# A change to a kernel

A Trainium2 kernel in Tile. Each change is traced through the code before it is run; then its result is given, and at the end why.

## The inputs

From the reference program:

~~~python
D_MODEL = 1024
BATCH = 1
SEQ = 512
DEPTH = 2
HEAD_DIM = 64
ROPE_DIM = HEAD_DIM // 4
ROPE_THETA = 500000.0
NORM_EPS = 1e-6
NEG_INF = -1e30
FORCE_SCORE = 1e6
MOBA_HEADS = D_MODEL // (2 * HEAD_DIM)
MOBA_BLOCK = 256
MOBA_TOPK = 3
MOBA_QCHUNK = 32
DIFF_HEADS = D_MODEL // (4 * HEAD_DIM)
DIFF_VDIM = 2 * HEAD_DIM
DIFF_QCHUNK = 128
MOBA_W = MOBA_HEADS * HEAD_DIM
DIFF_QK_W = DIFF_HEADS * 2 * HEAD_DIM
DIFF_V_W = DIFF_HEADS * DIFF_VDIM
EVEN_IN = 3 * MOBA_W + 2 * DIFF_QK_W + DIFF_V_W
EVEN_MIX = MOBA_W + DIFF_V_W
NSA_HEADS = D_MODEL // HEAD_DIM
NSA_GROUP = 4
NSA_KV_HEADS = NSA_HEADS // NSA_GROUP
CMP_BLOCK = 32
CMP_STRIDE = 16
CMP_HIDDEN = 256
SLC_BLOCK = 64
SLC_TOPN = 16
WINDOW = 512
NSA_QCHUNK = 16
NSA_Q_W = NSA_HEADS * HEAD_DIM
NSA_KV_W = NSA_KV_HEADS * HEAD_DIM
ODD_IN = NSA_Q_W + 6 * NSA_KV_W + 3 * NSA_HEADS
ODD_MIX = NSA_Q_W
MOE_GROUPS = 4
MOE_PER_GROUP = 4
MOE_EXPERTS = MOE_GROUPS * MOE_PER_GROUP
MOE_TOPK = 2
MOE_FF = 256
def setup_inputs(seed: int = 0) -> dict:
    key = jax.random.key(seed)
    ks = jax.random.split(key, 28)
    D = D_MODEL
    def nrm(k, shape, std):
        return jax.random.normal(k, shape, jnp.float32) * std
    return {
        'x': nrm(ks[0], (BATCH, SEQ, D), 1.0),
        'c': nrm(ks[1], (BATCH, D), 1.0),
        'norm1_g': 1.0 + nrm(ks[2], (DEPTH, D), 0.02),
        'norm2_g': 1.0 + nrm(ks[3], (DEPTH, D), 0.02),
        'final_g': 1.0 + nrm(ks[4], (D,), 0.02),
        'ada_w': nrm(ks[5], (DEPTH, D, 6 * D), 0.5 * D ** -0.5),
        'ada_b': nrm(ks[6], (DEPTH, 6 * D), 0.02),
        'ev_w_in': nrm(ks[7], (N_EVEN, D, EVEN_IN), D ** -0.5),
        'ev_w_out': nrm(ks[8], (N_EVEN, EVEN_MIX, D), EVEN_MIX ** -0.5),
        'ev_lambda': nrm(ks[9], (N_EVEN, 4, HEAD_DIM), 0.1),
        'ev_subln_g': 1.0 + nrm(ks[10], (N_EVEN, DIFF_VDIM), 0.02),
        'od_w_in': nrm(ks[11], (N_ODD, D, ODD_IN), D ** -0.5),
        'od_w_out': nrm(ks[12], (N_ODD, ODD_MIX, D), ODD_MIX ** -0.5),
        'od_cmp_pos': nrm(ks[13], (N_ODD, 2, CMP_BLOCK, HEAD_DIM), 0.1),
        'od_cmp_w1': nrm(ks[14], (N_ODD, 2, CMP_BLOCK * HEAD_DIM, CMP_HIDDEN), (CMP_BLOCK * HEAD_DIM) ** -0.5),
        'od_cmp_b1': nrm(ks[15], (N_ODD, 2, CMP_HIDDEN), 0.01),
        'od_cmp_w2': nrm(ks[16], (N_ODD, 2, CMP_HIDDEN, HEAD_DIM), CMP_HIDDEN ** -0.5),
        'od_cmp_b2': nrm(ks[17], (N_ODD, 2, HEAD_DIM), 0.01),
        'moe_wg': nrm(ks[18], (DEPTH, D, MOE_GROUPS), D ** -0.5),
        'moe_bg': nrm(ks[19], (DEPTH, MOE_GROUPS), 0.01),
        'moe_we': nrm(ks[20], (DEPTH, D, MOE_EXPERTS), D ** -0.5),
        'moe_be': nrm(ks[21], (DEPTH, MOE_EXPERTS), 0.01),
        'moe_w_gate': nrm(ks[22], (DEPTH, MOE_EXPERTS, D, MOE_FF), D ** -0.5),
        'moe_w_up': nrm(ks[23], (DEPTH, MOE_EXPERTS, D, MOE_FF), D ** -0.5),
        'moe_w_down': nrm(ks[24], (DEPTH, MOE_EXPERTS, MOE_FF, D), MOE_FF ** -0.5),
    }
def setup_inputs(seed=0):
    import zlib
    import numpy as np
    out = dict(_drawn_inputs(seed))
    spreads = {}
    factors = {'norm1_g': 8.0,
     'norm2_g': 3.867,
     'final_g': 8.384,
     'ev_lambda': 8.0,
     'ev_subln_g': 8.0,
     'od_cmp_pos': 5.939,
     'od_cmp_b1': 8.0,
     'od_cmp_b2': 26.249,
     'moe_bg': 7.323,
     'moe_be': 8.0}
    for name, (base, spread) in spreads.items():
        noise = np.random.default_rng([zlib.crc32(name.encode()), seed]).standard_normal(out[name].shape)
        drawn = base * np.exp(spread * noise) if base else spread * noise
        out[name] = jnp.asarray(drawn.astype(out[name].dtype))
    for name, factor in factors.items():
        out[name] = (out[name] * factor).astype(out[name].dtype)
    return out
~~~

## The kernel

This version passes the check below. Parts that the changes do not touch are left out, as marked.

~~~python
import math
from contextlib import ExitStack
import concourse.bass as bass
import concourse.tile as tile
from concourse import mybir
from concourse.masks import make_identity
from concourse._compat import with_exitstack
F32 = mybir.dt.float32
F32R = mybir.dt.float32r
BF = mybir.dt.bfloat16
I32 = mybir.dt.int32
AF = mybir.ActivationFunctionType
ALU = mybir.AluOpType
AX = mybir.AxisListType
D = 1024
S = 512
NT = 4
KC = 8
EPS = 1e-6
NEXP = 16
FF = 256
# ... lines 22 to 27 stand in the diff
    nc = tc.nc
    PSUM = bass.MemoryType.PSUM
    def mkpool(name, side="left"):
        return tc.tile_pool(name=name, bufs=1, side=side, reuse_waits="tile")
    cst = ctx.enter_context(mkpool("cst"))
    wp = ctx.enter_context(mkpool("wp"))
    dr = ctx.enter_context(tc.tile_pool(name="dr", bufs=1, space=bass.MemoryType.DRAM))
    pp = ctx.enter_context(tc.tile_pool(name="pp", bufs=1, space=PSUM))
    def ps(tag, dt=F32):
        return pp.tile([128, 512], dt, name="ps" + tag, tag=tag, bufs={"S": 3, "P": 2, "T": 2, "O": 1}[tag])
# ... lines 38 to 43 stand in the diff
    nc.vector.tensor_copy(identr, ident)
    identb = cst.tile([128, 128], BF, name="identb")
    nc.vector.tensor_copy(identb, ident)
# ... lines 47 to 56 stand in the diff
    ropec = load_const("k_ropec", [128, NT, 16])
    ropes = load_const("k_ropes", [128, NT, 16])
    cmask = load_const("k_cmask", [128, 128], BF)
# ... lines 60 to 63 left out
    cmpmT = load_const("k_cmpmaskT", [128, S], BF)
# ... lines 65 to 67 left out
    ones1 = cst.tile([128, 1], F32, name="ones1")
    nc.gpsimd.memset(ones1, 1.0)
    load = {"a": 0.0, "d": 0.0}
    def cost(a=0.0, d=0.0):
        load["a"] += a
        load["d"] += d
    def evac(o, i, n, which=None):
        ca, cd = n / 1.2 + 60, n / 0.96 + 65
        if which == "a" or (which is None and load["a"] + ca <= load["d"] + cd):
            load["a"] += ca
            nc.scalar.copy(o, i)
        else:
            load["d"] += cd
            nc.vector.tensor_copy(o, i)
    ct = cst.tile([128, KC], F32, name="ct")
    nc.sync.dma_start(ct, A["c"].rearrange("a (p k) -> p (a k)", k=KC))
    ce = cst.tile([128, KC], F32, name="ce")
    nc.scalar.activation(ce, ct, AF.Exp, scale=-1.0)
    nc.vector.tensor_scalar(ce, ce, 1.0, None, op0=ALU.add)
    nc.vector.reciprocal(ce, ce)
    cs = cst.tile([128, KC, 32], F32, name="cs")
    nc.gpsimd.memset(cs, 0.0)
# ... lines 90 to 99 stand in the diff
            v = src.rearrange("(k p) c -> p k c", p=128)
        nc.sync.dma_start(t[:, :, o:o + n], v[:, 4 * q:4 * q + 4, c0:c0 + n])
        return t
    def ada_half(l, part, c, pool, keep=None):
# ... lines 104 to 111 stand in the diff
                                 start=(q == 1), stop=(q == 0), tile_position=(0, 32 * k))
        if keep is not None:
            evac(keep, p[:, :256], 256)
            return
        r = pool.tile([128, 256], F32, name="adap", tag="adap", bufs=1)
        evac(r, p[:, :256], 256)
        nc.sync.dma_start(modp[l][part][:, c * 256:(c + 1) * 256], r[0:128:32, :])
    def ada_cols(l, part, name, pool):
        r = pool.tile([128, 4, 256], F32, name="adak", tag="adak", bufs=2)
        for c in range(4):
            ada_half(l, part, c, pool, keep=r[:, c, :])
        p = ps("O")
# ... lines 124 to 128 left out
        b = wp.tile([128, KC], F32, name="mcb", tag="mcb", bufs=2)
# ... lines 130 to 133 left out
    def mod_col(l, part, name, rows="(p k) -> p k"):
# ... lines 135 to 137 left out
        b = wp.tile([128, KC], F32, name="mcb", tag="mcb", bufs=2)
# ... lines 139 to 143 left out
    def mod_affine(l, sh, sc, g_ap, nm, rows="(p k) -> p k", pool=None):
        g = cst.tile([128, KC], F32, name=f"g{nm}")
        nc.sync.dma_start(g, g_ap.rearrange(rows, k=KC))
# ... lines 147 to 149 left out
    def mod_store(l, part, i):
        o = mod_col(l, part, f"g{l}_{part}")
        nc.sync.dma_start(modg[l][i].rearrange("a (p k) -> p (a k)", k=KC), o)
    def mod_bcast(l, i, pool):
        t = pool.tile([128, D], F32, name=f"gb{i}")
        nc.sync.dma_start(t, modg[l][i].to_broadcast([128, D]))
        return t
    def rstd_of(ms, n, count, eps=None):
        r = wp.tile([128, 4], F32, name="rstd", tag="rstd", bufs=3)
        nh = wp.tile([128, 4], F32, name="nh", tag="nh", bufs=3)
# ... lines 160 to 166 left out
    def normed(xs, ns, junk):
        for i in range(NT):
            ms = wp.tile([128, 1], F32, name="ms", tag="ms", bufs=4)
            nc.scalar.activation(junk, xs[i], AF.Square, accum_out=ms)
            r = rstd_of(ms, 1, D)
            if i % 2:
                nc.gpsimd.tensor_scalar(ns[i], xs[i], r[:, 0:1], 1.0, op0=ALU.mult, op1=ALU.mult)
            else:
                nc.vector.tensor_scalar(ns[i], xs[i], r[:, 0:1], None, op0=ALU.mult)
    def split(hi, lo, src, n, pool_lo=False):
        nc.scalar.copy(hi, src)
        e = nc.gpsimd if pool_lo else nc.vector
        e.tensor_tensor(lo, src, hi.bitcast(F32), op=ALU.subtract)
        cost(n / 1.2 + 93, 0 if pool_lo else n / 0.96 + 65)
    def feat(ns, s, b, hT=None, hi=None, lo=None, pool=None):
        for k in range(KC):
            t = ps("T")
            for i in range(NT):
                nc.tensor.transpose(t[:, i * 128:(i + 1) * 128], ns[i][:, k::KC], ident)
            if hT is None:
                f = pool.tile([128, S], F32, name="ftmp", tag="raw", bufs=2)
                nc.vector.tensor_scalar(f, t, s[:, k:k + 1], b[:, k:k + 1], op0=ALU.mult, op1=ALU.add)
                split(hi[:, k, :], lo[:, k, :], f, S, pool_lo=(k % 2 == 1))
            elif k % 2:
# ... lines 191 to 204 stand in the diff
                    o += m
                parts.append((w, 0, n))
# ... lines 207 to 232 stand in the diff
            consume(i, banks[i // per][:, ob:ob + n])
            yield
    class Background:
        def __init__(self):
            self.q = []
        def add(self, gen):
            self.q.append(gen)
        def step(self, n=1):
            while n > 0 and self.q:
                try:
                    next(self.q[0])
                    n -= 1
                except StopIteration:
                    self.q.pop(0)
        def flush(self):
            while self.q:
                self.step(100)
    bg = Background()
    def run(gen):
        for _ in gen:
            pass
# ... lines 254 to 261 stand in the diff
            pool = self.pool
            ta = pool.tile([128, 4, 16], F32, name="ra", tag="ra", bufs=2)
            tb = pool.tile([128, 4, 16], F32, name="rb", tag="rb", bufs=2)
            c = ropec[:, i:i + 1, :].to_broadcast([128, nh, 16])
            sn = ropes[:, i:i + 1, :]
            nc.vector.tensor_tensor(ta[:, :nh], raw[:, :, 0:16], c, op=ALU.mult)
            nc.vector.tensor_tensor(tb[:, :nh, 0:8], raw[:, :, 8:16],
                                    sn[:, :, 0:8].to_broadcast([128, nh, 8]), op=ALU.mult)
            nc.vector.tensor_tensor(tb[:, :nh, 8:16], raw[:, :, 0:8],
                                    sn[:, :, 8:16].to_broadcast([128, nh, 8]), op=ALU.mult)
            nc.vector.tensor_tensor(raw[:, :, 0:16], ta[:, :nh], tb[:, :nh], op=ALU.add)
            cost(0, 500)
        def q_tile(self):
            return self.pool.tile([128, 4, S], F32R, name="qT", tag="qT", bufs=2)
        def k_tile(self):
            return self.pool.tile([128, 4, 2, S], F32R, name="kT", tag="kT", bufs=2)
        def q_chunk(self, w, c0, qT):
            pool = self.pool
            def use(i, p):
                raw = pool.tile([128, 4, 64], F32, name="raw", tag="raw", bufs=2)
                nc.scalar.activation(raw, p.rearrange("p (h d) -> p h d", h=4), AF.Copy, scale=0.125)
                cost(300)
                self.rope(raw, i, 4)
                st = pool.tile([128, 4, 128], F32R, name="qst", tag="st", bufs=2)
                split(st[:, :, 0:64], st[:, :, 64:128], raw, 256)
                t = ps("T", F32R)
                for h in range(4):
                    nc.tensor.transpose(t[:, h * 128:(h + 1) * 128], st[:, h, :], identr)
                evac(qT[:, :, i * 128:(i + 1) * 128], t.bitcast(F32).rearrange("p (h t) -> p h t", h=4), 512)
            return self.proj([(w, c0, 256)], use)
        def k_chunk(self, w, c0, kT):
            pool = self.pool
            def use(i, p):
                raw = pool.tile([128, 4, 64], F32, name="raw", tag="raw", bufs=2)
                evac(raw, p.rearrange("p (h d) -> p h d", h=4), 256)
                self.rope(raw, i, 4)
                st = pool.tile([128, 4, 192], F32R, name="kst", tag="st", bufs=2)
                split(st[:, :, 0:64], st[:, :, 64:128], raw, 256)
                evac(st[:, :, 128:192], st[:, :, 0:64].bitcast(F32), 256)
                for v in range(2):
                    t = ps("T", F32R)
                    for h in range(4):
                        nc.tensor.transpose(t[:, h * 128:(h + 1) * 128], st[:, h, 64 * v:64 * v + 128], identr)
                    evac(kT[:, :, v, i * 128:(i + 1) * 128], t.bitcast(F32).rearrange("p (h t) -> p h t", h=4), 512)
            return self.proj([(w, c0, 256)], use)
        def v_chunk(self, w, c0, v, o):
            return self.proj([(w, c0, 256)], lambda i, p: evac(v[:, i, o:o + 256], p, 256))
        def scores(self, qh, kh):
            pool = self.pool
            sm = pool.tile([128, NT], F32, name="sm", tag="sm", bufs=6)
            P = []
# ... lines 313 to 315 left out
                    bank = ps("S")
# ... lines 317 to 323 left out
                e = pool.tile([128, n], F32, name="P", tag=f"P{i}", bufs=4)
# ... lines 325 to 331 left out
        def transposed(self, P):
            pool = self.pool
            w = [512, 384, 384]
            pt = [pool.tile([128, w[b]], F32, name="PT", tag=f"PT{b}", bufs=2) for b in range(3)]
            loc = [(0, 0), (1, 0), (2, 0), (2, 256)]
            for b, js in enumerate(((0,), (1,), (2, 3))):
                t = ps("T")
                for j in js:
                    for i in range(j, NT):
                        o = loc[j][1] + (i - j) * 128
                        nc.tensor.transpose(t[:, o:o + 128], P[i][:, j * 128:(j + 1) * 128], ident)
                evac(pt[b], t[:, :w[b]], w[b])
            return [pt[loc[j][0]][:, loc[j][1]:loc[j][1] + (4 - j) * 128] for j in range(4)]
        def pv(self, o, heads, v, start, stop):
            for j in range(4):
                for r0, (PT, c0) in zip((0, 64), heads):
                    nc.tensor.matmul(o[r0:r0 + 64, j * 128:512], v[:, j, c0:c0 + 64], PT[j],
                                     start=(start and j == 0), stop=(stop and j == 3), tile_position=(0, r0))
    def alloc_o(pool):
        t = [pool.tile([128, 2, S], F32, name="oT", tag="nrm", bufs=4) for _ in range(4)]
        return [t[k // 2][:, k % 2, :] for k in range(8)]
    def even_attn(l, bp, ns, s1, b1, ada):
        with mkpool(f"at{l}") as pool:
            at = Attn(pool)
            feat(ns, s1, b1, hi=at.hi, lo=at.lo, pool=pool)
            oT = alloc_o(bp)
            w = A["ev_w_in"][0]
            lam4 = pool.tile([128, 256], F32, name="lam4", tag="raw", bufs=2)
            nc.sync.dma_start(lam4, A["ev_lambda"].rearrange("a b c -> a (b c)").to_broadcast([128, 256]))
            l4 = lam4.rearrange("p (b c) -> p b c", b=4)
            lpr = pool.tile([128, 2, 64], F32, name="lpr", tag="raw", bufs=2)
# ... lines 363 to 367 left out
            nc.vector.tensor_tensor(nlam, ls[:, 1:2], ls[:, 0:1], op=ALU.subtract)
            nc.vector.tensor_scalar(nlam, nlam, -LAMBDA_INIT, None, op0=ALU.add)
# ... lines 370 to 378 stand in the diff
                    bg.step(per)
# ... lines 380 to 392 stand in the diff
                P1, sm1 = at.scores(qT[:, 2 * hd + 1], kT[:, 2 * hd + 1])
                bg.step(2 * per)
                nc.vector.reciprocal(sm1, sm1)
                nc.vector.scalar_tensor_tensor(sm1, sm1, nlam, sm0, op0=ALU.mult, op1=ALU.mult)
                e0 = pool.tile([128, NT], F32, name="e0", tag="e0", bufs=2)
                nc.vector.scalar_tensor_tensor(e0, sm0, EPS, sm0, op0=ALU.mult, op1=ALU.mult)
# ... lines 399 to 411 stand in the diff
                for i in range(NT):
                    nc.scalar.activation(ob[:, i, :], o[:, i * 128:(i + 1) * 128], AF.Square,
                                         accum_out=ms[:, i:i + 1])
                r = rstd_of(ms, NT, 128, e0)
                for i in range(NT):
                    nc.vector.tensor_scalar(ob[:, i, :], o[:, i * 128:(i + 1) * 128], r[:, i:i + 1], None,
                                            op0=ALU.mult)
                cost(1000, 800)
                t = ps("T")
                for i in range(NT):
# ... lines 422 to 481 stand in the diff
            feat(ns, s1, b1, hi=at.hi, lo=at.lo, pool=pool)
            w = A["od_w_in"][0]
# ... lines 484 to 491 left out
            craw = pool.tile([128, NT, 8, 2, 64], F32, name="craw", tag="kT", bufs=2)
            blk2 = pool.tile([128, 2, 16, 4, 32], F32, name="blk2", tag="kT", bufs=2)
            hr = bp.tile([128, 2, 4, 4, 32], F32, name="hr", tag="nrm", bufs=4)
            def use_c(a):
                def use(i, p):
                    raw = craw[:, i, 4 * a:4 * a + 4]
                    v = p.rearrange("p (h d) -> p h d", h=4)
                    evac(raw[:, :, 0, :], v, 256)
                    if a == 0:
                        at.rope(raw[:, :, 0, :], i, 4)
# ... lines 502 to 508 stand in the diff
                pt = ps("O")
                nc.tensor.transpose(pt[:, 0:16], posr.rearrange("l h d -> l (h d)"), ident[:16, :16])
# ... lines 511 to 514 left out
                for g in range(4):
                    t = ps("T")
# ... lines 517 to 519 left out
                    for hf in range(2):
                        r0 = 64 * hf
                        nc.vector.tensor_tensor(
                            blk[r0:r0 + 64, :, g, 0:31],
                            t[r0:r0 + 64, 16 * hf:16 * hf + 496].rearrange("p (n l) -> p l n", l=16),
                            pos[r0:r0 + 64, :, None].to_broadcast([64, 16, 31]), op=ALU.add)
                        cost(0, 600)
# ... lines 527 to 533 stand in the diff
                        for li in range(4):
                            lp = 4 * q + li
                            nc.tensor.matmul(hid[:, fo * 128:(fo + 1) * 128], wt[:, li, fo::2],
                                             blk[:, lp].rearrange("p g n -> p (g n)"),
                                             start=(lp == 0 and fo == 0), stop=(lp == 15),
                                             skip_group_check=True)
                b1c = small([128, 2], "b1c")
                nc.sync.dma_start(b1c, A["od_cmp_b1"][0, a].rearrange("(p o) -> p o", o=2))
                hx = small([128, 2, 128], "hx")
                for fo in range(2):
                    nc.scalar.activation(hx[:, fo], hid[:, fo * 128:(fo + 1) * 128], AF.Identity,
                                         bias=b1c[:, fo:fo + 1])
                ht = small([128, 2, 128], "ht")
                nc.vector.tensor_tensor(ht, hx, hx, op=ALU.mult)
                nc.vector.tensor_scalar(ht, ht, 0.044715, 1.0, op0=ALU.mult, op1=ALU.add)
                nc.vector.tensor_tensor(ht, ht, hx, op=ALU.mult)
                nc.scalar.activation(ht, ht, AF.Tanh, scale=math.sqrt(2.0 / math.pi))
                nc.vector.scalar_tensor_tensor(ht, ht, 1.0, hx, op0=ALU.add, op1=ALU.mult)
                nc.vector.tensor_scalar(ht, ht, 0.5, None, op0=ALU.mult)
                if a == 0:
                    w2 = small([128, 2, 2, 64], "w2")
# ... lines 555 to 558 left out
                    kc = ps("O")
# ... lines 560 to 566 left out
                else:
                    w2 = small([128, 2, 2, 64], "w2")
# ... lines 569 to 575 left out
                        vc = ps("O")
# ... lines 577 to 588 left out
            oT = alloc_o(bp)
            ksT, kwT = at.k_tile(), at.k_tile()
            def use_vw(i, p):
                evac(vw[:, i, :], p[:, :256], 256)
                nc.scalar.activation(gt[:, i, :], p[:, 256:304], AF.Exp, scale=-1.0)
            run(at.proj([(w, cvw, 256), (w, cgl, 48)], use_vw))
            run(at.k_chunk(w, cks, ksT))
            run(at.k_chunk(w, ckw, kwT))
            nc.vector.tensor_scalar(gt, gt, 1.0, None, op0=ALU.add)
            nc.vector.reciprocal(gt, gt)
            nc.vector.tensor_tensor(g3[:, :, :, 0], g3[:, :, :, 0], zmask[:, :, None].to_broadcast([128, NT, 16]),
                                    op=ALU.mult)
            def cmp_probs(g, qT):
                st = ps("S")
                nc.tensor.matmul(st, identb, cmpmT, start=True, stop=False, skip_group_check=True)
                for v in range(2):
                    for h in range(4):
# ... lines 606 to 612 stand in the diff
                    nc.tensor.transpose(sc[:, i * 128:(i + 1) * 128], ss[:, i * 128:(i + 1) * 128], ident)
# ... lines 614 to 620 stand in the diff
                nc.vector.reciprocal(cm, cm)
                c4 = cm.rearrange("p (i h) -> p i h", i=NT)
                nc.vector.tensor_tensor(c4, c4, g3[:, :, 4 * g:4 * g + 4, 0], op=ALU.mult)
                nc.gpsimd.tensor_tensor(pc, pc, cm[:, :, None].to_broadcast([128, 16, 32]), op=ALU.mult)
                cost(500, 2000)
                t = ps("T")
# ... lines 627 to 633 stand in the diff
            def finish_last(*next_pair):
                if pend:
                    g, h0, b, heads, v, pcT = pend.pop()
                    if b == 0:
# ... lines 638 to 644 stand in the diff
                            r0 = 64 * (h % 2)
                            nc.tensor.matmul(o[r0:r0 + 64, :], cmpV[g][:, h, :], pcT, start=False, stop=True,
                                             tile_position=(0, r0))
                        evac(oT[(g * 4 + h0) // 2], o, 512)
# ... lines 649 to 662 stand in the diff
                            heads.append(P)
                        finish_last(g, h0, b, heads, v, pcT)
            qT = at.q_tile()
            run(at.q_chunk(w, 0, qT))
# ... lines 667 to 694 stand in the diff
                         for n in ("moe_w_gate", "moe_w_up", "moe_w_down"))
        gu = pool.tile([128, 2, KC, FF], F32, name="gu", tag="gu", bufs=4)
        dn = pool.tile([128, 2, D], F32, name="dn", tag="dn", bufs=3)
# ... lines 698 to 701 left out
    def moe(l, mp, x, proj):
        s2, b2 = mod_affine(l, 3, 4, A["norm2_g"][l], f"m{l}")
        nD = dr.tile([S, D], F32, name=f"nD{l}")
        yD = dr.tile([2 * S, D], F32, name=f"yD{l}")
        W = {}
        def weights(e):
            if e not in W and e < NEXP:
                W[e] = expert_weights(mp, l, e)
            return W.get(e)
        def route_weights():
            sn, bn = mod_affine(l, 3, 4, A["norm2_g"][l], f"n{l}", "(k p) -> p k")
# ... lines 713 to 719 left out
            p = ps("O")
# ... lines 721 to 729 left out
        lp = ps("S")
        def rt(c):
# ... lines 732 to 744 left out
        with mkpool(f"moe{l}", "right") as fp:
# ... lines 746 to 752 left out
            ns = [sm([128, D], f"n2_{i}") for i in range(NT)]
# ... lines 754 to 759 left out
            lg_ps = ps("O")
# ... lines 761 to 791 left out
            rk = ps("O")
# ... lines 793 to 816 left out
            def ffn(j, groups, ix, wcol):
                xT = fp.tile([128, KC, 128], F32, name="xT", tag="xT", bufs=2)
                for kk in range(2):
# ... lines 820 to 823 left out
                    for k4 in range(4):
                        k = kk * 4 + k4
                        if kk:
                            nc.scalar.activation(xT[:, k, :], t[:, k4 * 128:(k4 + 1) * 128], AF.Identity,
                                                 scale=s2[:, k:k + 1], bias=b2[:, k:k + 1])
# ... lines 829 to 831 left out
                hp = ps("S")
# ... lines 833 to 847 left out
                    yp = ps("P")
# ... lines 849 to 862 left out
                    OH[b] = fp.tile([128, NT, 4, CAP], BF, name="oh", tag="oh", bufs=2)
# ... lines 864 to 868 left out
            def place_tile(t):
# ... lines 870 to 872 left out
                lo, hi = {0: (0, 2), 1: (1, 3), 2: (2, 4)}[j]
                of, cd = slots(t, cod)
                tb = ps("O")
# ... lines 876 to 895 left out
            wv, wt = sm([128, NT, NEXP], "wv"), sm([128, NT, NEXP], "wt")
# ... lines 897 to 907 left out
            w2 = sm([128, NT], "w2")
# ... lines 909 to 930 left out
            for t in range(SLOT_TILES):
                b, j = t // 3, t % 3
                lo, hi = {0: (0, 2), 1: (1, 3), 2: (2, 4)}[j]
                of, cd = slots(t, wc)
                tb = ps("O")
# ... lines 936 to 939 left out
                groups = [weights((4 * t + q) // 3) for q in range(4)]
# ... lines 941 to 948 left out
            with tc.If(rv > CAP):
                with tc.For_i(0, NEXP, 1) as e:
                    gu, dn = expert_weights(mp, l, e)
                    for r in range(1, -(-S // CAP)):
                        rr = fp.tile([128, NT, 1], F32, name="rr", tag="rr", bufs=2)
                        nc.vector.tensor_scalar(rr, rm[:, :, bass.ds(e, 1)], -float(CAP * r), None, op0=ALU.add)
                        oh = fp.tile([128, NT, 4, CAP], BF, name="oh", tag="oh", bufs=2)
# ... lines 956 to 958 left out
                        tb = ps("O")
                        for i in range(NT):
                            nc.tensor.matmul(tb[:, 0:4], oh[:, i, 0:2, :].rearrange("p e s -> p (e s)")[:, 0:128],
# ... lines 962 to 966 left out
                        tb = ps("O")
                        for i in range(NT):
                            nc.tensor.matmul(tb[:, 0:3], oh[:, i, 0:2, :].rearrange("p e s -> p (e s)")[:, 0:128],
# ... lines 970 to 974 left out
            for i in range(NT):
                yt = mp.tile([128, 2, D], F32, name="yt", tag="dn", bufs=3)
                nc.sync.dma_start(yt, yD[i * 256:(i + 1) * 256, :].rearrange("(p a) c -> p a c", a=2))
# ... lines 978 to 995 stand in the diff
    ns = [bp.tile([128, D], F32, name="nrm", tag="nrm", bufs=4) for _ in range(NT)]
    with mkpool("ada0") as ap:
        g = cst.tile([128, KC], F32, name="ga0")
        nc.sync.dma_start(g, A["norm1_g"][0].rearrange("(p k) -> p k", k=KC))
# ... lines 1000 to 1023 stand in the diff
        nc.sync.dma_start(fg, A["final_g"].rearrange("(a d) -> a d", a=1).to_broadcast([128, D]))
        ns = [pool.tile([128, D], F32, name=f"fn{i}") for i in range(NT)]
        normed(x, ns, junk)
        for i in range(NT):
            nc.vector.tensor_tensor(ns[i], ns[i], fg, op=ALU.mult)
            nc.sync.dma_start(out[0, i * 128:(i + 1) * 128, :], ns[i])
    ctx_m[1].__exit__(None, None, None)
_INS = ['x', 'c', 'norm1_g', 'norm2_g', 'final_g', 'ada_w', 'ada_b', 'ev_w_in', 'ev_w_out', 'ev_lambda',
        'ev_subln_g', 'od_w_in', 'od_w_out', 'od_cmp_pos', 'od_cmp_w1', 'od_cmp_b1', 'od_cmp_w2',
        'od_cmp_b2', 'moe_wg', 'moe_bg', 'moe_we', 'moe_be', 'moe_w_gate', 'moe_w_up', 'moe_w_down']
def shape_constants():
    import numpy as np
    f = np.float32
    pos = np.arange(S, dtype=f)
# ... lines 1038 to 1088 left out
~~~

## The check

Each version is built for the chip and then run in the instruction-level simulator with its race detector on. The run must end, and the outputs must be finite and agree with the reference within bounds. A version can fail by a data race, a semaphore race, a deadlock, NaN or inf, wrong values, a read of memory that it has not written, or a refusal by the build. The simulator fills memory that was never written with NaN and refuses most reads of bytes that still belong to an earlier tile. Tile gives a tile its slot at its first write; tiles of one tag take their slots in the order in which the code first writes them, while other ready work may be reordered; a deadlock over slots is found when the kernel is built. The race detector takes semaphore waits and drains, with what follows from them, as order. Queue order serves between TensorE's matmuls and transposes, except in the row-tile case below; on another engine it does not order a compute instruction's write after an earlier compute instruction's read, whatever the distance. It also counts as data races, when nothing orders them, two engines on one PSUM bank and 32-partition quadrant, reads included; two matmuls from different row tiles of one tiling mode into one bank and quadrant; and two Pool instructions in which different Q7 cores both read or both write the same 16 partitions, the cores being counted from each operand's start partition. A wait on an engine's compute instruction covers its earlier compute instructions. Most reads of SBUF or PSUM bytes last written under another tensor's name are refused, padding included.

## Change 1, to the kernel above

~~~diff
--- before.py
+++ after.py
@@ -22,6 +22,8 @@
 CAP = 96
 SLOT_TILES = NEXP * CAP // 128
 BIG = 8192.0
+N_ADA = (4, 10, 10)
+WB = 5
 LAMBDA_INIT = 0.8 - 0.6 * math.exp(-0.3 * 0)
 @with_exitstack
 def hybrid_kernel(ctx: ExitStack, tc: tile.TileContext, A: dict, out: bass.AP, dbg=None):
@@ -38,6 +40,7 @@
     def dump(name, ap):
         if dbg is not None and name in dbg:
             nc.sync.dma_start(dbg[name], ap)
+    x = [cst.tile([128, D], F32, name=f"x{i}") for i in range(NT)]
     ident = cst.tile([128, 128], F32, name="ident")
     make_identity(nc, ident)
     identr = cst.tile([128, 128], F32R, name="identr")
@@ -47,10 +50,12 @@
     onesb = cst.tile([128, 128], BF, name="onesb")
     nc.gpsimd.memset(onesb, 1.0)
     def load_const(name, shape, dt=F32):
-        t = cst.tile(shape, F32, name="c_" + name)
+        if dt == F32:
+            t = cst.tile(shape, F32, name="c_" + name)
+            nc.sync.dma_start(t, A[name])
+            return t
+        t = wp.tile([128, 4, 256], F32, name="w", tag="w", bufs=WB).rearrange("p a b -> p (a b)")[:, :shape[1]]
         nc.sync.dma_start(t, A[name])
-        if dt == F32:
-            return t
         b = cst.tile(shape, dt, name="b_" + name)
         nc.vector.tensor_copy(b, t)
         return b
@@ -90,10 +95,9 @@
     nc.vector.tensor_tensor(cs[:, :, 0:1], ct[:, :, None], ce[:, :, None], op=ALU.mult)
     modp = [[dr.tile([4, D], F32, name=f"modp{l}_{p}") for p in range(6)] for l in range(2)]
     modg = [[dr.tile([1, D], F32, name=f"modg{l}_{p}") for p in range(2)] for l in range(2)]
-    xD = dr.tile([S, D], F32, name="xD")
     def raw_piece(src, q, c0, n, o=0, t=None, rows="p"):
         if t is None:
-            t = wp.tile([128, 4, 256], F32, name="w", tag="w", bufs=4)
+            t = wp.tile([128, 4, 256], F32, name="w", tag="w", bufs=WB)
         if rows == "p":
             v = src.rearrange("(p k) c -> p k c", k=KC)
         else:
@@ -104,8 +108,7 @@
         p = ps("S")
         ts = []
         for q in range(2):
-            t = pool.tile([128, 4, 256], F32, name="wa", tag="wa", bufs=2 if l or part > 1 else 4)
-            ts.append(raw_piece(A["ada_w"][l], q, part * D + c * 256, 256, t=t))
+            ts.append(raw_piece(A["ada_w"][l], q, part * D + c * 256, 256))
         for q in (1, 0):
             for k in range(4):
                 nc.tensor.matmul(p[32 * k:32 * k + 32, :256], cs[:, 4 * q + k, :], ts[q][:, k, :],
@@ -191,14 +194,14 @@
                 nc.scalar.activation(hT[:, k, :], t, AF.Identity, scale=s[:, k:k + 1], bias=b[:, k:k + 1])
             else:
                 nc.vector.tensor_scalar(hT[:, k, :], t, s[:, k:k + 1], b[:, k:k + 1], op0=ALU.mult, op1=ALU.add)
-    def product(xh, xl, cols, consume, pool, rows="p", scale=None):
+    def product(xh, xl, cols, consume, pool, rows="p", scale=None, qs=(0, 1)):
         n = sum(c[2] for c in cols)
         per = 2 if n <= 256 else 1
         banks = [ps("P") for _ in range(2)] + [ps("S") for _ in range(NT // per - 2)]
-        for q in range(2):
+        for q in qs:
             parts = []
             if n <= 256:
-                w = wp.tile([128, 4, 256], F32, name="w", tag="w", bufs=4)
+                w = wp.tile([128, 4, 256], F32, name="w", tag="w", bufs=WB)
                 o = 0
                 for src, c0, m in cols:
                     raw_piece(src, q, c0, m, o, w, rows)
@@ -207,26 +210,27 @@
             else:
                 o = 0
                 for src, c0, m in cols:
-                    w = wp.tile([128, 4, 256], F32, name="w", tag="w", bufs=4)
+                    w = wp.tile([128, 4, 256], F32, name="w", tag="w", bufs=WB)
                     raw_piece(src, q, c0, m, 0, w, rows)
                     parts.append((w, o, m))
                     o += m
             for w, o, m in parts:
-                wh = pool.tile([128, 4, 256], F32R, name="wh", tag="wh", bufs=2)
-                wl = pool.tile([128, 4, 256], F32R, name="wl", tag="wl", bufs=2)
                 if scale is not None:
                     nc.gpsimd.tensor_tensor(w, w, scale[:, None, :].to_broadcast([128, 4, 256]), op=ALU.mult)
-                split(wh[:, :, :m], wl[:, :, :m], w[:, :, :m], 4 * m)
                 for k4 in range(4):
-                    k = 4 * q + k4
+                    if k4 % 2 == 0:
+                        wh = pool.tile([128, 2, 256], F32R, name="wh", tag="wh", bufs=2)
+                        wl = pool.tile([128, 2, 256], F32R, name="wl", tag="wl", bufs=2)
+                        split(wh[:, :, :m], wl[:, :, :m], w[:, k4:k4 + 2, :m], 2 * m)
+                    k = 4 * (q - qs[0]) + k4
                     for i in range(NT):
                         tk = slice(i * 128, (i + 1) * 128)
                         ob = (i % per) * 256 + o
                         dst = banks[i // per][:, ob:ob + m]
                         for v, (xx, ww) in enumerate(((xh, wh), (xl, wh), (xh, wl))):
                             first = k == 0 and v == 0 and i % per == 0 and o == 0
-                            nc.tensor.matmul(dst, xx[:, k, tk], ww[:, k4, :m], start=first,
-                                             stop=(k == KC - 1 and v == 2), skip_group_check=True)
+                            nc.tensor.matmul(dst, xx[:, k, tk], ww[:, k4 % 2, :m], start=first,
+                                             stop=(k == 4 * len(qs) - 1 and v == 2), skip_group_check=True)
                     yield
         for i in range(NT):
             ob = (i % per) * 256
@@ -254,8 +258,8 @@
     class Attn:
         def __init__(self, pool):
             self.pool = pool
-            self.hi = pool.tile([128, KC, S], F32R, name="hTh")
-            self.lo = pool.tile([128, KC, S], F32R, name="hTl")
+            self.hi = pool.tile([128, KC, S], F32R, name="hTh", tag="hTh")
+            self.lo = pool.tile([128, KC, S], F32R, name="hTl", tag="hTl")
         def proj(self, cols, consume):
             return product(self.hi, self.lo, cols, consume, self.pool)
         def rope(self, raw, i, nh):
@@ -370,9 +374,13 @@
             sub = pool.tile([128, 1], F32, name="sub")
             nc.sync.dma_start(sub, A["ev_subln_g"].rearrange("a d -> d a"))
             nc.vector.tensor_scalar(sub, sub, 1.0 - LAMBDA_INIT, None, op0=ALU.mult)
-            va = pool.tile([128, NT, 512], F32, name="v", tag="v", bufs=2)
-            vb = pool.tile([128, NT, 512], F32, name="v", tag="v", bufs=2)
-            def moba_pair(hh, qT, kT):
+            pend = []
+            def lag(finish):
+                if pend:
+                    pend.pop()()
+                if finish is not None:
+                    pend.append(finish)
+            def moba_pair(hh, qT, kT, v):
                 heads = []
                 for h in (hh % 4, hh % 4 + 1):
                     P, sm = at.scores(qT[:, h], kT[:, h])
@@ -380,13 +388,15 @@
                     nc.vector.reciprocal(sm, sm)
                     at.normalise(P, sm)
                     heads.append(P)
-                heads = [(at.transposed(P), (hh + h) * 64) for h, P in enumerate(heads)]
-                bg.step(2 * per)
-                o = ps("O")
-                at.pv(o, heads, va, True, True)
-                evac(oT[hh // 2], o, 512)
-                bg.step(2 * per)
-            def diff_head(hh, qT, kT):
+                def finish():
+                    hs = [(at.transposed(P), (hh % 4 + h) * 64) for h, P in enumerate(heads)]
+                    bg.step(2 * per)
+                    o = ps("O")
+                    at.pv(o, hs, v, True, True)
+                    evac(oT[hh // 2], o, 512)
+                    bg.step(2 * per)
+                lag(finish)
+            def diff_head(hh, qT, kT, v):
                 hd = hh % 2
                 P0, sm0 = at.scores(qT[:, 2 * hd], kT[:, 2 * hd])
                 bg.step(per)
@@ -399,13 +409,15 @@
                 for i in range(NT):
                     nc.vector.scalar_tensor_tensor(P0[i], P1[i], sm1[:, i:i + 1], P0[i], op0=ALU.mult, op1=ALU.add)
                 cost(0, 1600)
+                lag(lambda: diff_finish(hh, v, P0, e0))
+            def diff_finish(hh, v, P0, e0):
                 PT = at.transposed(P0)
                 bg.step(per)
                 o = ps("O")
                 for i in range(NT):
                     for j in range(i + 1):
                         nc.tensor.matmul(o[:, i * 128:(i + 1) * 128], PT[j][:, (i - j) * 128:(i - j + 1) * 128],
-                                         vb[:, j, hh * 128:(hh + 1) * 128], start=(j == 0), stop=(j == i))
+                                         v[:, j, hh % 2 * 128:(hh % 2 + 1) * 128], start=(j == 0), stop=(j == i))
                 bg.step(per)
                 ob = pool.tile([128, NT, 128], F32, name="ob", tag="ob", bufs=1)
                 ms = pool.tile([128, NT], F32, name="obms", tag="obms", bufs=2)
@@ -422,60 +434,38 @@
                     nc.tensor.transpose(t[:, i * 128:(i + 1) * 128], ob[:, i, :], ident)
                 nc.scalar.activation(oT[4 + hh], t, AF.Copy, scale=sub)
                 cost(600)
-            def ada_step(n):
-                for _ in range(n):
-                    if ada:
-                        ada_half(l=ada[0][0], part=ada[0][1], c=ada[0][2], pool=pool)
-                        la, pa, ca = ada.pop(0)
-                        if ca == 3 and pa in (2, 5):
-                            mod_store(la, pa, 0 if pa == 2 else 1)
-                        yield
-            groups = [(0, 512, 1024, va, 0), (256, 768, 1280, va, 256),
-                      (1536, 2048, 2560, vb, 0), (1792, 2304, 2816, vb, 256)]
-            def mixed(gens, n):
-                m = sum(12 for _ in gens)
-                done = i = 0
-                a = ada_step(n)
-                for g in gens:
-                    for _ in g:
-                        i += 1
-                        yield
-                        while done < n and done * m < i * n:
-                            done += 1
-                            next(a, None)
-                            yield
-                for _ in a:
-                    yield
+            groups = [(0, 512, 1024), (256, 768, 1280), (1536, 2048, 2560), (1792, 2304, 2816)]
             def group_proj(gi):
-                cq, ck, cv, v, o = groups[gi]
+                cq, ck, cv = groups[gi]
                 qT, kT = at.q_tile(), at.k_tile()
-                return qT, kT, [at.v_chunk(w, cv, v, o), at.q_chunk(w, cq, qT), at.k_chunk(w, ck, kT)]
-            n_ada = [6, 10, 10, 10, 4]
-            qT, kT, gens = group_proj(0)
-            run(mixed(gens, n_ada[0]))
+                v = pool.tile([128, NT, 256], F32, name="v", tag="v", bufs=2)
+                return (qT, kT, v), [at.v_chunk(w, cv, v, 0), at.q_chunk(w, cq, qT), at.k_chunk(w, ck, kT)]
+            cur, gens = group_proj(0)
+            run(mixed(gens, [ada_units([ada.pop(0)], pool) for _ in range(N_ADA[0])]))
             for gi in range(4):
-                na = n_ada[gi + 1]
                 if gi < 3:
-                    nq, nk, gens = group_proj(gi + 1)
-                    bg.add(mixed(gens, na))
-                    steps = 36 + na
+                    na = N_ADA[gi + 1] if gi < 2 else len(ada)
+                    nxt, gens = group_proj(gi + 1)
+                    bg.add(mixed(gens, [ada_units([ada.pop(0)], pool) for _ in range(na)]))
+                    per = -(-(36 + na) // 12)
                 else:
-                    bg.add(ada_step(1000))
-                    steps = len(ada)
-                per = -(-steps // 12)
+                    bg.add(out_half(l, A["ev_w_out"][0], 0, oT, pool, ("hTh", "hTl")))
+                    per = 3
                 if gi < 2:
                     for h in (0, 2):
-                        moba_pair(4 * gi + h, qT, kT)
+                        moba_pair(4 * gi + h, *cur)
                 else:
                     for h in range(2):
-                        diff_head(2 * (gi - 2) + h, qT, kT)
+                        diff_head(2 * (gi - 2) + h, *cur)
+                if gi == 3:
+                    lag(None)
                 bg.flush()
                 if gi < 3:
-                    qT, kT = nq, nk
+                    cur = nxt
             for k in range(8):
                 dump(f"oT{l}_{k}", oT[k])
         return oT
-    def odd_attn(l, bp, ns):
+    def odd_attn(l, bp, ns, ada):
         s1, b1 = mod_affine(l, 0, 1, A["norm1_g"][l], f"a{l}")
         with mkpool(f"at{l}") as pool:
             at = Attn(pool)
@@ -502,7 +492,8 @@
                     nc.gpsimd.tensor_scalar(raw[:, :, 1, :], raw[:, :, 0, :], 1.0, 1.0, op0=ALU.mult, op1=ALU.mult)
                 return use
             def small(shape, name):
-                return pool.tile(shape, F32, name=name, tag="c_" + name, bufs=1)
+                tag, n = {"posr": ("P0", 4), "hx": ("P2", 4), "ht": ("P2", 4), "w2": ("P3", 4)}.get(name, ("c_" + name, 1))
+                return pool.tile(shape, F32, name=name, tag=tag, bufs=n)
             def compress(a):
                 posr = small([16, 2, 64], "posr")
                 nc.sync.dma_start(posr, A["od_cmp_pos"][0, a].rearrange("(h l) d -> l h d", h=2))
@@ -527,7 +518,7 @@
                 hid = ps("S")
                 w1 = A["od_cmp_w1"][0, a].rearrange("(h l d) f -> h d l f", h=2, l=16)
                 for q in range(4):
-                    wt = wp.tile([128, 4, 256], F32, name="w", tag="w", bufs=4)
+                    wt = wp.tile([128, 4, 256], F32, name="w", tag="w", bufs=WB)
                     for hf in range(2):
                         nc.sync.dma_start(wt[64 * hf:64 * hf + 64], w1[hf, :, 4 * q:4 * q + 4, :])
                     for fo in range(2):
@@ -606,7 +597,7 @@
                         nc.tensor.matmul(st[32 * h:32 * h + 32, :], cmpK[:, v, g * 32:g * 32 + 32].bitcast(F32),
                                          qT[:, h, :].bitcast(F32), start=False, stop=(v == 1),
                                          skip_group_check=True, tile_position=(0, 32 * h))
-                ss = pool.tile([128, S], F32, name="pcT", tag="pcT", bufs=2)
+                ss = pool.tile([128, S], F32, name="pcT", tag="pcT", bufs=1)
                 evac(ss, st, 512)
                 sc = ps("T")
                 for i in range(NT):
@@ -614,7 +605,7 @@
                 s3 = sc.rearrange("p (a n) -> p a n", n=32)
                 cm = pool.tile([128, 16], F32, name="cm", tag="cm", bufs=2)
                 nc.vector.tensor_reduce(cm, s3, axis=AX.X, op=ALU.max)
-                pc = pool.tile([128, 16, 32], F32, name="pc", tag="pc", bufs=1)
+                pc = pool.tile([128, 16, 32], F32, name="pc", tag="raw", bufs=2)
                 nc.vector.tensor_tensor(pc, s3, cm[:, :, None].to_broadcast([128, 16, 32]), op=ALU.subtract)
                 nc.scalar.activation(pc, pc, AF.Exp)
                 nc.vector.tensor_reduce(cm, pc, axis=AX.X, op=ALU.add)
@@ -627,7 +618,7 @@
                 for i in range(NT):
                     nc.tensor.transpose(t[:, i * 128:(i + 1) * 128],
                                         pc[:, 4 * i:4 * i + 4].rearrange("p h n -> p (h n)"), ident)
-                pcT = pool.tile([128, S], F32, name="pcT", tag="pcT", bufs=2)
+                pcT = pool.tile([128, S], F32, name="pcT", tag="pcT", bufs=1)
                 evac(pcT, t, 512)
                 return pcT
             pend = []
@@ -638,7 +629,7 @@
                         acc[0] = ps("O")
                     o = acc[0]
                     heads = [(at.transposed(P), g * 64) for P in heads]
-                    bg.step()
+                    bg.step(2)
                     at.pv(o, heads, v, b == 0, False)
                     if b == 1:
                         for h in (h0, h0 + 1):
@@ -649,14 +640,14 @@
                 if next_pair:
                     pend.append(next_pair)
             acc = [None]
-            def group(g, qT):
+            def group(g, qT, per):
                 pcT = cmp_probs(g, qT)
                 for h0 in (0, 2):
                     for b, (kT, v) in enumerate(((ksT, vs), (kwT, vw))):
                         heads = []
                         for h in (h0, h0 + 1):
                             P, sm = at.scores(qT[:, h], kT[:, g])
-                            bg.step()
+                            bg.step(per)
                             nc.vector.reciprocal(sm, sm)
                             nc.vector.tensor_tensor(sm, sm, g3[:, :, g * 4 + h, 1 + b], op=ALU.mult)
                             at.normalise(P, sm)
@@ -667,28 +658,57 @@
             for g in range(4):
                 if g < 3:
                     nq = at.q_tile()
-                    bg.add(at.q_chunk(w, (g + 1) * 256, nq))
-                group(g, qT)
+                    na = -(-len(ada) // (3 - g))
+                    bg.add(mixed([at.q_chunk(w, (g + 1) * 256, nq)], [ada_units([ada.pop(0)], pool) for _ in range(na)]))
+                    per = -(-(12 + na) // 12)
+                else:
+                    bg.add(out_half(l, A["od_w_out"][0], 0, oT, pool, ("hTh", "hTl")))
+                    per = 3
+                group(g, qT, per)
+                if g == 3:
+                    finish_last()
                 bg.flush()
                 qT = nq
-            finish_last()
             for k in range(8):
                 dump(f"oT{l}_{k}", oT[k])
         return oT
-    def out_proj(l, w, oT, x, rt):
-        with mkpool(f"op{l}", "right") as pool:
-            g1 = mod_bcast(l, 0, pool)
-            oh = pool.tile([128, KC, S], F32R, name="oh")
-            ol = pool.tile([128, KC, S], F32R, name="ol")
-            for k in range(KC):
-                split(oh[:, k], ol[:, k], oT[k], S, pool_lo=(k % 2 == 1))
-            for c in range(4):
-                cc = slice(c * 256, (c + 1) * 256)
-                def use(i, p):
-                    nc.vector.tensor_tensor(x[i][:, cc], p, x[i][:, cc], op=ALU.add)
-                    cost(0, 340)
-                run(product(oh, ol, [(w, c * 256, 256)], use, pool, rows="k", scale=g1[:, cc]))
+    def out_half(l, w, half, oT, pool, tags, rt=None):
+        o2 = pool.tile([128, 2, 4, S], F32R, name="o2", tag=tags[0])
+        g1 = pool.tile([128, D], F32, name="g1b", tag=tags[1])
+        nc.sync.dma_start(g1, modg[l][0].to_broadcast([128, D]))
+        for k in range(4):
+            split(o2[:, 0, k], o2[:, 1, k], oT[4 * half + k], S, pool_lo=(k % 2 == 1))
+            yield
+        for c in range(4):
+            cc = slice(c * 256, (c + 1) * 256)
+            def use(i, p):
+                nc.vector.tensor_tensor(x[i][:, cc], p, x[i][:, cc], op=ALU.add)
+                cost(0, 340)
+            for _ in product(o2[:, 0], o2[:, 1], [(w, c * 256, 256)], use, pool, rows="k", scale=g1[:, cc],
+                             qs=(half,)):
+                yield
+            if rt is not None:
                 rt(c)
+    def ada_units(units, pool):
+        for l, part, c in units:
+            ada_half(l, part, c, pool)
+            if c == 3 and part in (2, 5):
+                mod_store(l, part, 0 if part == 2 else 1)
+            yield
+    def mixed(gens, extra):
+        m, n = 12 * len(gens), len(extra)
+        done = i = 0
+        for g in gens:
+            for _ in g:
+                i += 1
+                yield
+                while done < n and done * m < i * n:
+                    done += 1
+                    for _ in extra.pop(0):
+                        yield
+        while extra:
+            for _ in extra.pop(0):
+                yield
     def expert_weights(pool, l, e):
         wg_, wu_, wd_ = ((A[n][l, e] if isinstance(e, int) else
                           A[n][l, bass.ds(e, 1)].rearrange("o a b -> (o a) b"))
@@ -978,18 +998,15 @@
                 nc.vector.tensor_tensor(x[i], x[i], yt[:, 0], op=ALU.add)
                 nc.vector.tensor_tensor(x[i], x[i], yt[:, 1], op=ALU.add)
                 dump(f"x{l}_{i}", x[i])
-    def layer_tail(l, w, bp, oT, xsrc):
+    def layer_tail(l, w, oT):
         mp = ctx_m[l].__enter__()
-        x = [mp.tile([128, D], F32, name=f"xn{i}") for i in range(NT)]
-        for i in range(NT):
-            nc.sync.dma_start(x[i], xsrc(i))
         def proj(rt):
-            out_proj(l, w, oT, x, rt)
+            with mkpool(f"op{l}", "right") as pool:
+                run(out_half(l, w, 1, oT, pool, ("o2", "g1b"), rt))
             bctx[l].__exit__(None, None, None)
             for i in range(NT):
                 dump(f"xa{l}_{i}", x[i])
         moe(l, mp, x, proj)
-        return x
     ctx_m = [mkpool(f"mx{l}") for l in range(2)]
     bctx = [mkpool(f"bp{l}", "right") for l in range(2)]
     bp = bctx[0].__enter__()
@@ -1000,24 +1017,22 @@
         s1 = ada_cols(0, 1, "sa0", ap)
         nc.vector.scalar_tensor_tensor(s1, s1, 1.0, g, op0=ALU.add, op1=ALU.mult)
         for i in range(NT):
-            nc.sync.dma_start(ns[i], A["x"][0, i * 128:(i + 1) * 128, :])
+            nc.sync.dma_start(x[i], A["x"][0, i * 128:(i + 1) * 128, :])
         junk = ap.tile([128, D], F32, name="junk")
-        normed(ns, ns, junk)
+        normed(x, ns, junk)
         b1 = ada_cols(0, 0, "ba0", ap)
     ada = [(0, p, c) for p in (2, 4, 3, 5) for c in range(4)]
-    ada += [(1, p, c) for p in (1, 0, 2, 4, 3, 5) for c in range(4)]
+    ada += [(1, p, c) for p in (1, 0) for c in range(4)]
     oT = even_attn(0, bp, ns, s1, b1, ada)
-    x = layer_tail(0, A["ev_w_out"][0], bp, oT, lambda i: A["x"][0, i * 128:(i + 1) * 128, :])
+    layer_tail(0, A["ev_w_out"][0], oT)
     bp = bctx[1].__enter__()
     ns = [bp.tile([128, D], F32, name="nrm", tag="nrm", bufs=4) for _ in range(NT)]
     with mkpool("nj", "right") as jp:
         junk = jp.tile([128, D], F32, name="junk")
         normed(x, ns, junk)
-    for i in range(NT):
-        nc.sync.dma_start(xD[i * 128:(i + 1) * 128, :], x[i])
     ctx_m[0].__exit__(None, None, None)
-    oT = odd_attn(1, bp, ns)
-    x = layer_tail(1, A["od_w_out"][0], bp, oT, lambda i: xD[i * 128:(i + 1) * 128, :])
+    oT = odd_attn(1, bp, ns, [(1, p, c) for p in (2, 4, 3, 5) for c in range(4)])
+    layer_tail(1, A["od_w_out"][0], oT)
     with mkpool("fin", "right") as pool:
         junk = pool.tile([128, D], F32, name="junk")
         fg = pool.tile([128, D], F32, name="fg")
~~~

### Trace

**Step 1. Inventory, in diff order.**
- `N_ADA`, `WB = 5`: constants.
- `x` becomes four `cst` tiles, [128, 1024] F32.
- `load_const`: BF constants are staged through tag `w`.
- `raw_piece`, `ada_half`: `w` gets 5 slots; tag `wa` is gone. `xD` is gone.
- `product`: argument `qs`; `wh`/`wl` are [128, 2, 256], split every second `k4`.
- `Attn`: tags `hTh`, `hTl`.
- `even_attn`: each head's finish is held back one unit (`lag`); `v` is a [128, NT, 256] tile per group, bufs=2; `out_half` runs in the background of group 3.
- `small`: `posr`, `hx`, `ht`, `w2` move to tags `P0`, `P2`, `P3`.
- `compress`: `wt` uses `WB`.
- `cmp_probs`: `ss` and `pcT` on tag `pcT` go from bufs=2 to bufs=1; `pc` moves to tag `raw`.
- `group`/`finish_last`: step counts; a flushing `finish_last()` only at `g == 3`.
- `out_half`, `ada_units`, `mixed`: new shared helpers.
- `layer_tail` and driver: the reload of `x` and the `xD` store go; layer 1's ada parts 2, 4, 3, 5 move into `odd_attn`.

**Step 2. `load_const` staging.** The widest printed BF constant is `k_cmpmaskT`, 512 columns, within the 4*256 = 1024 floats of a `w` tile. The DMA writes `t` as sliced and `tensor_copy(b, t)` reads that same slice, so no unwritten column is read.

**Step 3. `product` with halves.** With `qs=(0, 1)`: q=0 gives k=0..3, q=1 gives k=4..7, and stop falls at k=7. With `qs=(1,)`: `k = 4 * (q - qs[0]) + k4` gives 0..3 and stop at 3. `o2[:, 0]` has four k planes, so the indices fit. At k4=0 `wh` holds planes 0 and 1 of the piece, at k4=2 planes 2 and 3; `ww[:, k4 % 2]` picks 0, 1, 0, 1. `first` still falls on one matmul per bank (k=0, v=0, i even for per=2). The PSUM flags therefore clear each bank once, as the Trainium skill's PSUM page asks of groups sharing a bank.

**Step 4. P slots under `lag` in `even_attn`.** A pending moba pair holds 2 tiles of each `P{i}`; the next pair writes 2 more before `lag(finish)` runs the old one. That is 4 of bufs=4. At the change to diff heads: 2 pending + P0 + P1 = 4. Between diff heads: 1 + 2 = 3. The slots suffice.

**Step 5. `v` with bufs=2.** Can group 2's `v` need group 0's slot too early? Group 0's last pair is pending when gi=1 starts. With na=10, per = ceil(46/12) = 4. Two scores give 8 steps; `finish` transposes, then steps 8 more, which takes `v_chunk` past its 8 product yields into `evac(v[...])` before `at.pv(o, hs, v, ...)` of group 0 is emitted. That evac waits for group 0's slot. The `pv` matmuls need PT (already transposed) and an O bank. The waiting evac holds only P banks, and no T or O tile is first written by the q product in those steps. Other ready work may be reordered, so `pv` can go and frees the slot. No cycle appears here.

**Step 6. Early `out_half`, even layer.** It reads `oT[0..3]`. `oT[3]` comes from moba hh=6, still pending at the end of gi=1 and finished in gi=2's first `lag`. The addition starts at gi=3, so the writer is emitted first. `o2` is 2*4*512*4 = 16 KiB, equal to `hTh`; the last reader of `hi` was flushed at the end of gi=2. `modg[0][0]` needs part 2, c=3, which is among the first `N_ADA[0]` = 4 units. In the odd layer part 2 is also first in `ada`, and half 0's `oT[0..3]` come from g=0 and g=1.

**Step 7. `small` retagged.** `posr` is 128 floats in `P0`, `hx` and `ht` 256 in `P2`, `w2` 256 in `P3`. Peak live tiles per tag are 2 for `P2`. The lengths of the `P{i}` tiles themselves are in lines left out; a tag takes the maximum, so the fit does not depend on them.

**Step 8. Tag `pcT` with bufs=1, within one group.** `ss` is written by `evac(ss, st, 512)` and read by four transposes into `sc`. `pcT` is written later by `evac(pcT, t, 512)`, where `t` descends from `sc`. `ss` is free by then, so one slot serves g=0: `ss0`, then `pcT0`.

**Step 9. Tag `pcT` across groups.** Who reads `pcT0` last? `nc.tensor.matmul(o[r0:r0 + 64, :], cmpV[g][:, h, :], pcT, ...)` in `finish_last`, for pairs with b == 1. Group 0 pends its units in order (h0,b) = (0,0), (0,1), (2,0), (2,1). Each `finish_last(g, h0, b, heads, v, pcT)` pops the previous entry and appends the new one. After the last iteration of g=0, (2,1) with `pcT0` is still in `pend`.

The driver then does `if g == 3: finish_last()`, which does not apply, and `bg.flush()`, which only runs projections and ada units. `group(1, ...)` opens with `pcT = cmp_probs(g, qT)`. Its `evac(ss, st, 512)` is the first write of `ss1` and needs the sole slot, held by `pcT0` until the pending matmul has read it.

**Step 10. Can that pending matmul be hoisted?** It is emitted only after g=1's first two scores, in `finish_last`. It accumulates into `o` after `at.pv(o, heads, v, ...)`, whose heads come from `at.transposed(P)`; each bank there is `t = ps("T")`. In code order the T tiles are: `sc` of g=1, `t` of `cmp_probs` g=1, then those of `transposed`. Tiles of one tag are first written in that order. So `transposed` follows `sc1`; `sc1` reads `ss1`; `ss1` waits for `pcT0`'s release; that waits for the matmul; the matmul waits for `transposed`. T's 2 banks do not help, since order blocks it, not count. The cycle is closed.

With the earlier bufs=2, `ss1` took the slot `ss0` had left while `pcT0` stayed live, and `pcT1` reused `ss1`'s slot. The removed slot was what broke the cycle.

**Step 11. Remaining places.** `pc` on `raw` (2 KiB) lives only within `cmp_probs`, where no `bg.step` interleaves; its last readers are transposes emitted there. `mixed` pops `extra` until it is empty, so all 16 odd units run: ceil(16/3) = 6, then 5, then 5. The SBUF total cannot be formed, since many tiles are left out; in `even_attn` the visible growth (`x` 16 KiB, one `w` 4 KiB) is met by the loss of `wa` (8 KiB), half of `wh`/`wl` (8 KiB) and half of `v` (8 KiB).

**Step 12. Weighing.** The slot cycle at g=1 of `odd_attn` is certain on every schedule and comes up while the kernel is built, before any value exists. No other step left an open fault. The forecast is a deadlock over slots: `ss` of group 1 against `pcT` of group 0.

Verdict before the run: it deadlocks (chance of passing: 4 in 100).

### Result

The version deadlocked.

~~~text
DeadlockException: Deadlock detected!
Tile nh_14226 (needed by I-14227, InstMemset from kernel.py::163) is waiting for a slot of tag 'nh' (without tag= or offset=, a tile's tag is its name) of pool 'wp' (bufs=3); all of that tag's slots are held by nh_12097, nh_14210, nh_14218.
Tile g1b_10855 (needed by I-10856, InstDMACopy from kernel.py::678) is waiting for a slot of tag 'hTl' of pool 'at1' (bufs=1); all of that tag's slots are held by hTl_6825.
Tile mcb_11660 (needed by I-11661, InstDMACopy from kernel.py::142) is waiting for a slot of tag 'mcb' (without tag= or offset=, a tile's tag is its name) of pool 'wp' (bufs=2); all of that tag's slots are held by mcb_10571, mcb_11649.
Tile o2_10854 (needed by I-10857, InstTensorCopy from kernel.py::180) is waiting for a slot of tag 'hTh' of pool 'at1' (bufs=1); all of that tag's slots are held by hTh_6824.
Tile pcT_9197 (needed by I-9198, InstTensorCopy from kernel.py::83) is waiting for a slot of tag 'pcT' (without tag= or offset=, a tile's tag is its name) of pool 'at1' (bufs=1); all of that tag's slots are held by pcT_8444.
Tile psS_9461 (needed by I-9462, InstMatmult from kernel.py::323) is waiting for a slot of tag 'S' of pool 'pp' (bufs=3); all of that tag's slots are held by psS_9187, psS_9438, psS_9453.
Tile P_9444 (needed by I-9445, InstActivation from kernel.py::329) is waiting for a slot of tag 'P0' of pool 'at1' (bufs=4); all of that tag's slots are held by P_9037, P_9108, P_9227, P_9301.
Tile w_9757 (needed by I-9758, InstDMACopy from kernel.py::105) is waiting for a slot of tag 'w' (without tag= or offset=, a tile's tag is its name) of pool 'wp' (bufs=5); all of that tag's slots are held by w_9488, w_9490, w_9627, w_9629, w_9755.
If the tiles on a line above must be live at the same time, raise bufs= for their tag or give some of them another tag.
  line 1100, in kernel: with _tile.TileContext(nc) as tc:
~~~

## Trying a fix

Steps 9 and 10 found this: `pcT_9197` is `ss` of group 1 and `pcT_8444` is group 0's `pcT`, on `bufs=1` of `at1`. The repair must emit the pending matmuls before `cmp_probs`; raising `bufs` would cost 2 KiB, which step 11 cannot budget.

~~~diff
--- before.py
+++ after.py
@@ -666,6 +666,5 @@
                     per = 3
                 group(g, qT, per)
-                if g == 3:
-                    finish_last()
+                finish_last()
                 bg.flush()
                 qT = nq
~~~

Every group now empties `pend` before the next `cmp_probs`, so the last reader of `pcT` and its T tiles precede `ss` in code order, and one slot serves. No tile grows, and the O tile of `acc[0]` is evacuated before the group ends. The carry-over of the pending unit into the next group is given up; the lag inside each group stays. The remaining risk is a value error, race or later slot fault in `out_half` or the left-out lines that the deadlock hid. Chance of passing: 80 in 100.

The patched version passed the check.

The pass bears out that the carried-over unit closed the cycle; the patched version was not run on a chip. The patch cures the fault. It gives up the chance to emit the pending unit behind the next group's `cmp_probs` and scores, and keeps the lag inside each group and `bufs=1`. "The repair must emit the pending matmuls before `cmp_probs`" is too strong: a second `pcT` slot, as before the change, also breaks this cycle.

## Why change 1 failed

The deciding rules are the stated slot rules: a tile gets its slot at its first write, and tiles of one tag are first written in code order. A deferred reader is therefore held back by the order of every tag it needs, here T, and not by its own operands alone.

The kernel before the change carried the same unit over into the next group, but `bufs=2` let `ss` take the slot its predecessor had left.

On a chip. The build stops while the instructions are being ordered, so no program exists and nothing reaches a chip.

The trace in hindsight. The forecast was right. Steps 9 and 10 decided it, and they hold: the pending `pcT` read crosses into group 1, and the order of the `ps("T")` tiles keeps the pending transposes behind `sc`.

Recounted: `o2` is 2*4*512*4 = 16 KiB; `P` slots peak at 2 + 2 = 4; ceil(46/12) = 4; the odd units split 6, 5, 5.

The space remark in step 11 rested on left-out lines. The patched version settles that `pc` on `raw`, the lagged finishes in `even_attn`, the two `v` slots and the early `out_half` build and pass the check, since it keeps them all.

To carry over. When a tile is read by work deferred past a first write that needs its slot, whether a change lowers `bufs` or defers the reader, follow the reader and what it waits for through the first-write order of every tag they need, to see whether it can run before that write.
